# A change to a kernel

A Trainium2 kernel in raw Bass. Each change is traced through the code before it is run; then its result is given, and at the end why.

## The inputs

From the reference program:

~~~python
D_MODEL = 1024
BATCH = 1
SEQ = 512
DEPTH = 1
MEM_LEN = 256
FOX_HEADS = 8
FOX_HEAD_DIM = 64
DSA_HEADS = 8
DSA_HEAD_DIM = 64
IDX_HEADS = 8
IDX_DIM = 64
MEM_HEADS = 4
MEM_HEAD_DIM = 128
BRANCH_WIDTH = 512
N_BRANCHES = 3
D_FF = 2816
ROPE_THETA = 10000.0
Q_BLOCK = 128
TOPK_MAX = 256
EPS = 1e-6
SPLIT_SIZES = (
    BRANCH_WIDTH, BRANCH_WIDTH, BRANCH_WIDTH,
    FOX_HEADS,
    BRANCH_WIDTH, DSA_HEAD_DIM, DSA_HEAD_DIM,
    IDX_HEADS * IDX_DIM, IDX_DIM, IDX_HEADS,
    BRANCH_WIDTH,
    N_BRANCHES * D_MODEL,
)
SPLIT_POINTS = tuple(int(v) for v in np.cumsum(SPLIT_SIZES)[:-1])
D_IN = int(sum(SPLIT_SIZES))
D_MIX = D_MODEL
C_CONV = D_MIX // 2
C_POOL = D_MIX - C_CONV
CONV_HEADS = 8
CONV_WIDTH = 31
POOL_WINDOWS = (2, 4, 8, 16)
N_POOL_GROUPS = len(POOL_WINDOWS)
POOL_GROUP = C_POOL // N_POOL_GROUPS
D_IN_2 = 2 * C_CONV + C_POOL
D_FF_2 = ((8 * D_MODEL // 3 + 255) // 256) * 256
RMS_EPS = 1e-6
LN_EPS = 1e-5
_drawn_inputs = setup_inputs
def setup_inputs(seed=0):
    out = dict(first_inputs(seed))
    for name, value in second_inputs(seed + 1).items():
        if name != "x":
            out[name + "_2"] = value
    return out
def setup_inputs(seed=0):
    import zlib
    import numpy as np
    out = dict(_drawn_inputs(seed))
    spreads = {}
    factors = {'ffn1_norm': 4.72,
     'mix_norm': 4.511,
     'mem_norm': 8.0,
     'fox_q_norm': 8.0,
     'fox_k_norm': 8.0,
     'dsa_q_norm': 8.0,
     'dsa_k_norm': 8.0,
     'mem_q_norm': 8.0,
     'mem_k_norm': 8.0,
     'ffn2_norm': 6.614,
     'b_in_2': 38.186,
     'b_dw_2': 20.163,
     'ln_g_2': 84.683,
     'ln_b_2': 200.0,
     'g_mix_2': 8.0,
     's_pool_2': 8.0,
     'g_ffn_2': 8.0}
    for name, (base, spread) in spreads.items():
        noise = np.random.default_rng([zlib.crc32(name.encode()), seed]).standard_normal(out[name].shape)
        drawn = base * np.exp(spread * noise) if base else spread * noise
        out[name] = __import__('jax').numpy.asarray(drawn.astype(out[name].dtype))
    for name, factor in factors.items():
        out[name] = (out[name] * factor).astype(out[name].dtype)
    return out
~~~

## The kernel

This version passes the check below. Parts that the changes do not touch are left out, as marked.

~~~python
from contextlib import ExitStack
import numpy as np
import concourse.bass as bass
from concourse import mybir
ALU = mybir.AluOpType
ACT = mybir.ActivationFunctionType
F32 = mybir.dt.float32
F32R = mybir.dt.float32r
BF16 = mybir.dt.bfloat16
I32 = mybir.dt.int32
P = 128
D = 1024
S = 512
MEM = 256
DK = D // P
# ... lines 16 to 18 left out
HD = 64
MHEADS = 4
FF = 2816
FC = FF // P
QB = S // P
TOPK = min(256, S // 4)
TAPS = 31
# ... lines 26 to 35 left out
RING = 4
LEAD = 2
FIRST = ((0, slice(0, 2 * P)), (0, slice(2 * P, 4 * P)), (1, slice(0, 4 * P)), (0, slice(4 * P, 8 * P)),
         (1, slice(4 * P, 8 * P)))
# ... lines 40 to 42 left out
IN_STEPS = (["ik"] + ["fq"] * 4 + ["fk"] * 4 + ["iq", "mq", "iq", "dq"] + ["fv", "km", "vm", "dq"] * 3
            + ["fv", "km", "vm", "dk", "mq", "iq", "mq", "mq", "iq"])
GATES = 3 * DK
# ... lines 46 to 52 stand in the diff
U_IN = U_DN1 + N_DN
U_BR = U_IN + N_IN
U_WO = U_BR + N_BR
U_GU2 = U_WO + N_WO
U_DN2 = U_GU2 + N_GU
# ... lines 58 to 106 left out
def build(nc, T):
    ctx = ExitStack()
    with ctx:
        base = [16512]
        def at(name, shape, dt, offset=None):
            size = int(np.prod(shape[1:])) * 4
            if offset is None:
                offset = base[0]
                base[0] += size + (-size) % 32
            return nc.alloc_sbuf_tensor_at(name, shape, dt, offset=offset)
        raw_at = base[0]
        raw = at("raw_weights", [P, RING, DK * P], F32)
        wl = at("weights_low", [P, RING, DK * P], F32R, raw_at)
        wh = at("weights_high", [P, RING, DK * P], F32R)
        h = at("residual", [P, DK, S], F32)
        x_at = base[0]
        xh = at("input_high", [P, DK, S], F32R)
        xl = at("input_low", [P, DK, S], F32R)
        big = base[0]
        base[0] += 2 * FC * S * 4
        K2 = S * 4
        hid_a = at("hidden_first", [P, 12, S], F32, x_at + 4 * K2)
        hid_b = at("hidden_rest", [P, FC - 12, S], F32, big + 12 * K2)
        hl_a = at("hidden_low_first", [P, 12, S], F32R, x_at + 4 * K2)
        hl_b = at("hidden_low_rest", [P, FC - 12, S], F32R, big + 12 * K2)
        hh_a = at("hidden_high_first", [P, 4, S], F32R, x_at)
# ... lines 133 to 140 stand in the diff
        fv = at("fox_v", [P, QB, BW], F32, big + 5 * K2)
        fk = at("fox_k", [P, 4, S], F32, big + 9 * K2)
# ... lines 143 to 169 left out
        ident = at("identity", [P, P], F32)
        ones = at("ones", [P, P], F32)
# ... lines 172 to 177 stand in the diff
        psum_a = at("pool_sum_a", [P, PADW + S], F32, base[0])
        km = at("mem_k", [P, 4, MEM], F32)
        psum_b = at("pool_sum_b", [P, PADW + S], F32, base[0])
# ... lines 181 to 185 left out
        mx8 = at("top8", [P, 8], F32)
        stat = at("softmax_stats", [P, 3, 4], F32)
# ... lines 188 to 196 stand in the diff
        def v(name, c=0):
            o = VEC_COLS[name][0] + c
# ... lines 199 to 217 left out
        bank = [ctx.enter_context(nc.psum_tensor(f"bank{i}", [P, S], F32)) for i in range(8)]
        sems = {}
        def sem(name):
            if name not in sems:
                sems[name] = ctx.enter_context(nc.semaphore(name))
            return sems[name]
        raw_loaded = [sem(f"raw_loaded{i}") for i in range(RING)]
        high_done, low_done, unit_done = sem("high_done"), sem("low_done"), sem("unit_done")
# ... lines 226 to 281 left out
        GAIN = {"ffn1": "ffn1_norm", "ffn2": "ffn2_norm", "ffn3": "g_ffn_2"}
        def hidden(f):
            return hid_a[:, f, :] if f < 12 else hid_b[:, f - 12, :]
# ... lines 285 to 288 left out
        def before(name, count):
            return ("g1", "g2", "g3").index(name) * count
        def halves_of(tile):
            return tile.rearrange("p (a n) -> p a n", n=HALF)
# ... lines 293 to 354 left out
        def _(pool):
            def low_part(u, i=None):
                pool.wait_ge(high_done, u + 1 if i is None else i * RING + (u + 1))
                pool.tensor_tensor(wl[:, u % RING, :], raw[:, u % RING, :], wh[:, u % RING, :].bitcast(F32),
                                   ALU.subtract).then_inc(low_done, 1)
# ... lines 360 to 369 left out
            def add_square(total, square):
                pool.tensor_tensor(total, total, square, ALU.add).then_inc(sem("squares_added"), 1)
                added_up[0] += 1
                pool.wait_ge(sem("squares_added"), added_up[0])
            def add_squares(name):
                for m in range(1, POOL_SQUARES):
                    pool.wait_ge(sem("input_square"), fed(name, m))
# ... lines 377 to 401 stand in the diff
            gate_up_lows("g1", DVE_LOWS, U_GU1)
            low_parts(U_DN1, U_IN + 2)
            add_squares("mix")
            pool.wait_ge(sem("squares_totalled"), totalled("mix"))
            for j in range(2, len(IN_STEPS) + 2):
# ... lines 407 to 412 left out
                if IN_STEPS[i] in NORM:
                    k, n = upto_step(IN_STEPS, NORM, i), tokens(IN_STEPS[i])
                    pool.wait_ge(sem("in_square_high"), k)
                    pool.tensor_tensor(sq_low[k % 2][:, 0:n], sq_in[k % 2][:, 0:n], sq_high[k % 2][:, 0:n].bitcast(F32),
                                       ALU.subtract).then_inc(sem("in_square_low"), 1)
            for g in range(GATES):
# ... lines 419 to 423 left out
                pool.tensor_tensor(gate_slot(g), gate_slot(g), rstd[:, :], ALU.mult).then_inc(sem("gates_scaled"), 1)
# ... lines 425 to 450 left out
        def _(pe):
            def products(out, u, k, rh, rl, start, stop):
# ... lines 453 to 456 left out
            def project(u, out, rh, rl, low_at, n=S, inside=None, behind=None, low=low_done):
                pe.wait_ge(low, low_at)
                for k in range(DK):
                    mm = products(out, u, k, rh[:, k, 0:n], rl[:, k, 0:n], k == 0, k == DK - 1)
                    if k == DK - 1:
                        mm.then_inc(unit_done, 1)
                    if k == behind:
                        inside()
# ... lines 465 to 500 left out
            def sums(name):
# ... lines 502 to 514 left out
            def gate_up(name, feed, u0):
                pair_start(feed, u0, bank[0][:, :], bank[1][:, :])
                if feed == "ffn1":
                    project(u0 + 2, bank[2][:, :], xh, xl, len(FIRST) + 1, inside=lambda: sums(feed), behind=DK - 1,
                            low=sem("first_low"))
                    project(u0 + 3, bank[3][:, :], xh, xl, len(FIRST) + 2, inside=lambda: spread_factor(feed), behind=2,
                            low=sem("first_low"))
                else:
# ... lines 523 to 566 stand in the diff
                        spread_unit(u0 + 4 + c, hh_b[:, bass.ds(i * 4 + c, 1), :].rearrange("p a n -> p (a n)"),
                                    hl_a[:, bass.ds(i * 4 + (c + 4), 1), :].rearrange("p a n -> p (a n)"), i * 4 + (u0 + c + 5))
                for f in range(12, FC - 2):
                    pe.wait_ge(sem("ff_split"), before(name, FC) + f + 1)
                    spread_unit(u0 + f, hidden_high(f), hidden_low(f), u0 + f + 1)
                pe.wait_ge(sem("ff_split"), before(name, FC) + FC)
# ... lines 573 to 587 left out
            def stepped(fill):
                n_steps = len(IN_STEPS)
                for j in range(2, n_steps + FLUSH):
                    if j == 2:
                        pair_start("mix", U_IN, proj[0][:, :], proj[1][:, :])
                    if j < n_steps:
# ... lines 594 to 599 left out
                        project(U_IN + j, proj[j % 3][:, 0:n], rh, rl, U_IN + j + 1, n,
                                    inside=lambda: spread_factor("mix") if j == 2 else head_sums(j - 2),
                                    behind=1 if j == 2 or late_sums(j - 2) else None)
# ... lines 603 to 898 left out
        def _(act):
            def high(u, i=None):
                wait, trip = (lambda c: c) if i is None else (lambda c: i * 4 + c), u // RING + 1
                act.wait_ge(raw_loaded[u % RING], 16 * trip if i is None else i * 16 + 16 * trip)
                if u >= RING or i is not None:
                    act.wait_ge(unit_done, wait(u - RING + 1))
                act.copy(wh[:, u % RING, :], raw[:, u % RING, :]).then_inc(high_done, 1)
            def after(u, i=None):
                if u + LEAD < UNITS:
                    high(u + LEAD, i=i)
# ... lines 909 to 916 left out
            def feed_root(name, src, n=QB, count=D, bias=0):
                act.wait_ge(sem("norm_sum"), nth(name))
                act.activation(root[:, 0, 0:n], src[:, 0:n], ACT.Sqrt, bias=eps[:, bias:bias + 1], scale=1.0 / count
                               ).then_inc(sem("norm_root"), 1)
# ... lines 921 to 932 left out
            def stepped():
                n_steps = len(IN_STEPS)
                for j in range(n_steps + FLUSH):
# ... lines 936 to 953 left out
                    if 0 <= i < n_steps and IN_STEPS[i] in NORM:
# ... lines 955 to 957 left out
                        act.activation(norm_banks[k % 2][:, 0:n], norm_banks[k % 2][:, 0:n], ACT.Sqrt, bias=eps[:, 0:1],
                                       scale=float(heads(kind)) / P).then_inc(sem("in_rooted"), 1)
# ... lines 960 to 979 left out
                    if 0 <= i < n_steps and IN_STEPS[i] in ROPE:
# ... lines 981 to 987 left out
                        for to in range(0, HD if kind in ("dk", "ik") else P, half):
                            of = to + (half if to % HD == 0 else -half)
# ... lines 990 to 994 left out
                    for t, step in ((ki, 0), (kd, IN_STEPS.index("dk"))):
                        if j == step + 4:
                            act.wait_ge(sem("in_roped"), upto_step(IN_STEPS, ROPE, step))
                            act.dma_start(t[HD:P, :], t[0:HD, :]).then_inc(sem("shared_keys"), 16)
            def gate_up(name, feed_name, u0):
                def silu(c, at):
                    act.wait_ge(sem("ff_gate"), before(name, FC) + at)
# ... lines 1002 to 1054 stand in the diff
            def rotary_tables():
                act.wait_ge(sem("angles"), 1)
                act.activation(turns[:, :], ang[:, :], ACT.Abs).then_inc(sem("act_own"), 1)
                act.activation(sin[:, :], ang[:, :], ACT.Sin).then_inc(sem("sine"), 1)
                act.wait_ge(sem("act_own"), 1)
                act.activation(cos[:, :], turns[:, :], ACT.Sin, bias=eps[:, 2:3], scale=-1.0
                               ).then_inc(sem("sine"), 1)
            def down(name, u0, loads=(), between=None):
                for f in range(FC - 2):
                    after(u0 + f)
                    if f == 0:
                        act.wait_ge(unit_done, u0)
# ... lines 1067 to 1070 left out
                for dst, src, name in loads:
                    act.dma_start(dst, T[src]).then_inc(sem(name), 16)
# ... lines 1073 to 1185 left out
            def stack(c):
                act.wait_ge(sem("glu_done"), c + 1)
                for b in range(STACK // 2, STACK):
                    for s in range(STACK):
                        act.dma_start(stacked_part(c, b, s), glu_part(c, b)).then_inc(sem(f"stacked_high{c}"), 16)
# ... lines 1191 to 1260 left out
        def _(dve):
            owned = [0]
            def own(ins):
                owned[0] += 1
                ins.then_inc(sem("dve_own"), 1)
                dve.wait_ge(sem("dve_own"), owned[0])
            def low(name, gain, m):
# ... lines 1268 to 1293 left out
            def factor(name):
# ... lines 1295 to 1300 left out
                dve.tensor_copy(rstd[:, :], bank[5][:, :]).then_inc(sem(f"{name}_factor"), 1)
                dve.wait_ge(sem(f"{name}_factor"), 1)
            def feed(name, gain, gathered, u_last, share, parts=True, count=DK):
                for m in range(count):
                    if m < DK - 1:
                        dve.wait_ge(sem(f"{gathered}_gathered"), m + 1)
                    else:
                        dve.wait_ge(unit_done, u_last + 1)
# ... lines 1309 to 1315 left out
            def gate_up(name, feed_name, u0):
                def plain(c):
                    p = c % 2
                    dve.wait_ge(unit_done, u0 + 2 * c + 1)
                    dve.tensor_tensor(tiles[p][:, :], bank[2 * p][:, :], rstd[:, :], ALU.mult
                                      ).then_inc(sem("ff_gate"), 1)
# ... lines 1322 to 1410 stand in the diff
                    dve.tensor_tensor(hidden_low(f), hidden(f), hidden_high(f).bitcast(F32), ALU.subtract
                                      ).then_inc(sem("ff_split"), 1)
            def stepped():
                n_steps = len(IN_STEPS)
                for j in range(n_steps + FLUSH):
                    if j - MEM_STEP == 12:
                        inverse("mem", MEM // P)
                    if j < n_steps:
# ... lines 1419 to 1424 left out
                        dve.wait_ge(unit_done, U_IN + j + 1)
# ... lines 1426 to 1429 left out
                    if 0 <= i < n_steps and IN_STEPS[i] in TURN:
# ... lines 1431 to 1433 left out
                        src = bank[4 + k % 2][:, 0:n].rearrange("p (b f) -> p b f", f=P)
                        if kind in ("fv", "vm"):
                            dst = fv if kind == "fv" else vm
# ... lines 1437 to 1439 left out
                        else:
                            for b in range(QB):
                                ins = dve.tensor_tensor(forget[:, 0, b, :], src[:, b, 0:HEADS],
# ... lines 1443 to 1448 left out
                    if 0 <= i < n_steps and IN_STEPS[i] in NORM:
# ... lines 1450 to 1453 left out
                        gain = ({"f": "fox_", "d": "dsa_", "m": "mem_", "k": "mem_"}[kind[0]]
# ... lines 1455 to 1605 left out
            for m in range(DK):
# ... lines 1607 to 1611 left out
                for n in range(3):
                    ins = dve.tensor_tensor(tiles[n][:, :], bank[3 * (m % 2) + n][:, :], gate_slot(n * DK + m),
# ... lines 1614 to 1662 left out
            def taps():
                for c, count in DVE_TAPS.items():
                    for k in range(count):
# ... lines 1666 to 1668 left out
                        else:
                            ins = dve.scalar_tensor_tensor(out=conv[:, c, :] if k == count - 1 else total, in0=src,
# ... lines 1671 to 1742 left out
            def last_residual():
                dve.wait_ge(unit_done, UNITS)
# ... lines 1745 to 1759 left out
def column_units(w):
    n = w.shape[1] // P
    return w.reshape(DK, P, n, P).transpose(2, 1, 0, 3).reshape(n, P, DK * P)
def row_units(w):
    return w.reshape(-1, P, D)
# ... lines 1765 to 1771 stand in the diff
    return np.concatenate([pools.reshape(4, P, DK * P), row_units(w[:BW])])
def in_units(w, w_mem):
    sizes = (BW, BW, BW, HEADS, BW, HD, HD, BW, HD, HEADS, BW, 3 * D)
    fq, fk, fv, ff, dq, dk, dv, iq, ik, iw, mq, g = np.split(w, np.cumsum(sizes)[:-1], axis=1)
    pad = np.zeros((D, P - HD - 2 * HEADS), w.dtype)
    cols = {"ik": np.concatenate([ik, ff, iw, pad], axis=1), "dk": np.concatenate([dk, dv], axis=1),
# ... lines 1778 to 1854 left out
~~~

## The check

Each version is built for the chip and then run in the instruction-level simulator with its race detector on. The run must end, and the outputs must be finite and agree with the reference within bounds. A version can fail by a data race, a semaphore race, a deadlock, NaN or inf, wrong values, a read of memory that it has not written, or a refusal by the build. The simulator fills memory that was never written with NaN and refuses most reads of bytes that still belong to an earlier tile.

## Change 1, to the kernel above

~~~diff
--- before.py
+++ after.py
@@ -46,7 +46,7 @@
 PLAIN = 4
 MIXED = FC - PLAIN
 HALF = S // 2
-D_OF, E_OF, F_OF, G_OF, B21, B22, B11, B12 = range(8)
+ND_OF, E_OF, NF_OF, NG_OF, B21, B22, B11, B12 = range(8)
 N_GU, N_DN, N_IN, N_BR, N_WO, N_IN2, N_WO2 = 2 * FC, FC, len(IN_STEPS) + GATES, 12, 8, 12, 8
 U_GU1 = 0
 U_DN1 = U_GU1 + N_GU
@@ -133,8 +133,6 @@
         hh_b = at("hidden_high_mid", [P, 14, S], F32R, big + 22 * K2)
         hh_c = at("hidden_high_end", [P, 4, S], F32R, big + 39 * K2)
         xmix = [at(f"input_mixed{k}", [P, 7, S], F32R, big + o * K2) for k, o in enumerate((0, 22, 29, 36))]
-        sums = [at(f"weight_sum{e}", [P, S], F32, big + (7 + e) * K2) for e in range(3)]
-        sum_l = [at(f"weight_sum_low{e}", [P, S], F32R, big + (7 + e) * K2) for e in range(3)]
         sum_h = [at(f"weight_sum_high{e}", [P, S], F32R, big + o * K2) for e, o in enumerate((10, 11, 43))]
         fq = at("fox_q", [P, 4, S], F32, big)
         kd = at("dsa_k", [P, S], F32, big + 4 * K2)
@@ -172,6 +170,7 @@
         bd = at("ones_by_head", [P, P], F32)
         cmask = at("causal_mask", [P, S], F32)
         rstd = at("token_factor", [P, S], F32)
+        cos_at = base[0]
         sig = at("glu_gate", [P, 2, S], F32, base[0])
         cos = at("rope_cos", [P, S], F32)
         sin = at("rope_sin", [P, S], F32)
@@ -188,9 +187,13 @@
         root = at("token_root", [P, 2, QB], F32)
         t_at = base[0]
         tiles = [at(f"tile{i}", [P, S], F32) for i in range(9)]
-        xsum = [at("input_sums0", [P, 8, HALF], F32, big + 12 * K2), at("input_sums1", [P, 8, HALF], F32, t_at + 4 * K2)]
-        work = at("pair_work", [P, 2, 4, HALF], F32, t_at + 2 * K2)
-        sixth = at("pair_sixth", [P, 2, HALF], F32, t_at + 6 * K2)
+        xsum = [at("input_sums0", [P, 8, HALF], F32, big + 12 * K2), at("input_sums1", [P, 8, HALF], F32, t_at + 4 * K2),
+                at("input_sums2", [P, 8, HALF], F32, cos_at)]
+        copies = at("product_copies", [P, 2, 3, HALF], F32, t_at + 4 * K2)
+        sums = [at(f"weight_sum{e}", [P, S], F32, o) for e, o in enumerate((*(big + (7 + e) * K2 for e in range(3)), cos_at + 5 * K2))]
+        sum_l = [at(f"weight_sum_low{e}", [P, S], F32R, o)
+                 for e, o in enumerate((*(big + (7 + e) * K2 for e in range(3)), cos_at + 5 * K2))]
+        quarter_low = at("quarter_low", [P, S], F32R, cos_at + 4 * K2)
         ident_h = at("identity_half", [P, P], BF16)
         mask_h = at("causal_mask_half", [P, P], BF16, big + 28 * K2 + 1536)
         assert base[0] <= 229368, base[0]
@@ -377,25 +380,40 @@
                     add_square(tiles[0][:, :], tiles[m][:, :])
             def mixed_input_low(name, k):
                 pool.wait_ge(sem("xmix_high"), before(name, 4) + k + 1)
-                pool.tensor_tensor(xmix[k][:, :, HALF:], xsum[k % 2][:, 0:7, :], xmix[k][:, :, 0:HALF].bitcast(F32),
-                                   ALU.subtract).then_inc(sem("xmix_low_first"), 1)
+                pool.tensor_tensor(xmix[k][:, :, HALF:], xsum[k][:, 0:7, :], xmix[k][:, :, 0:HALF].bitcast(F32),
+                                   ALU.subtract).then_inc(sem("xmix_low_pool"), 1)
             def gate_up_lows(name, first, u0):
+                def pair_low(q, i=None):
+                    def at(n, step):
+                        return n if i is None else i * step + n
+                    up, gate = u0 + 2 * (PLAIN + q), u0 + 2 * (PLAIN + q) + 1
+                    pool.wait_ge(sem("sum_low"), before(name, 72) + at(4 * q + 3, 8))
+                    pool.wait_ge(high_done, at(gate + 1, 4))
+                    for u in (up, gate):
+                        w = slice(S, 2 * S)
+                        pool.tensor_tensor(wl[:, u % RING, w], raw[:, u % RING, w], wh[:, u % RING, w].bitcast(F32),
+                                           ALU.subtract).then_inc(low_done, 1)
+                def next_quarter(q, i=None):
+                    def at(n, step):
+                        return n if i is None else i * step + n
+                    u = u0 + 2 * (PLAIN + q)
+                    pool.wait_ge(high_done, at(u + 1, 4))
+                    if q:
+                        pool.wait_ge(sem("copied"), before(name, 3 * MIXED) + at(3 * q - 2, 6))
+                    pool.tensor_tensor(quarter_low[:, :], raw[:, u % RING, 0:S], wh[:, u % RING, 0:S].bitcast(F32),
+                                       ALU.subtract).then_inc(sem("quarter_low"), 1)
                 for u in range(first, u0 + 2 * PLAIN):
                     low_part(u)
-                    if u in (u0 + 4, u0 + 5):
+                    if u in (u0 + 5, u0 + 6):
                         mixed_input_low(name, u - u0 - 4)
-                with pool.Fori(0, MIXED // 2) as i:
+                next_quarter(0)
+                with pool.Fori(0, MIXED // 2 - 1) as i:
                     for c in range(2):
-                        u = u0 + 2 * (PLAIN + c)
-                        for e in range(2):
-                            pool.wait_ge(sem("sum_high"), before(name, 54) + i * 6 + (3 * c + e + 1))
-                            pool.wait_ge(sem("sums"), before(name, 72) + i * 8 + (4 * c + 2 * e + 2))
-                            pool.tensor_tensor(sum_l[e][:, :], sums[e][:, :], sum_h[e][:, :].bitcast(F32), ALU.subtract
-                                               ).then_inc(sem("sum_low"), 1)
-                        pool.wait_ge(high_done, i * 4 + (u + 2))
-                        for s in (u % RING, (u + 1) % RING):
-                            pool.tensor_tensor(wl[:, s, :], raw[:, s, :], wh[:, s, :].bitcast(F32), ALU.subtract
-                                               ).then_inc(low_done, 1)
+                        pair_low(c, i)
+                        next_quarter(c + 1, i)
+                pair_low(MIXED - 2)
+                next_quarter(MIXED - 1)
+                pair_low(MIXED - 1)
             pool.wait_ge(sem("first_low"), len(FIRST) + DVE_LOWS - 2)
             pool.sem_inc(low_done, DVE_LOWS)
             pool.wait_ge(sem("squares_totalled"), DK - 1)
@@ -523,44 +541,65 @@
                     project(u0 + 2, bank[2][:, :], xh, xl, u0 + 3, inside=lambda: spread_factor(feed), behind=1)
                     project(u0 + 3, bank[3][:, :], xh, xl, u0 + 4)
                 for c in range(2, PLAIN):
-                    pe.wait_ge(sem("ff_banks"), before(name, FC) + c - 1)
+                    pe.wait_ge(sem("ff_banks"), before(name, PLAIN) + c - 1)
                     for g in range(2):
-                        u = u0 + 2 * c + g
-                        project(u, bank[2 * (c % 2) + g][:, :], xh, xl, u + 1)
-                pe.wait_ge(sem("xmix_low_first"), before(name, 2) + 2)
-                pe.wait_ge(sem("xmix_low_last"), before(name, 2) + 2)
-                with pe.Fori(0, MIXED // 2) as i:
+                        u, last = u0 + 2 * c + g, (c, g) == (PLAIN - 1, 1)
+                        project(u, bank[2 * (c % 2) + g][:, :], xh, xl, u + 1, behind=4 if last else None,
+                                inside=lambda: first_product(name, u0 + 2 * PLAIN))
+                with pe.Fori(0, MIXED // 2 - 1) as i:
                     for c in range(2):
-                        pe.wait_ge(sem("ff_banks"), before(name, FC) + i * 2 + (c + PLAIN - 1))
-                        mixed_pair(name, i, c, u0 + 2 * (PLAIN + c))
-            def mixed_product(out, high, low, of):
+                        mixed_pair(name, c, u0 + 2 * (PLAIN + c), i)
+                mixed_pair(name, MIXED - 2, u0 + N_GU - 4)
+                mixed_pair(name, MIXED - 1, u0 + N_GU - 2)
+            def mixed_product(out, high, low, of, first=True):
                 for k in range(4):
                     w = slice(k * P, (k + 1) * P)
-                    pe.matmul(out, high[:, w], xmix[k][:, of, 0:HALF], start=k == 0, stop=False)
-                    pe.matmul(out, low[:, w], xmix[k][:, of, 0:HALF], start=False, stop=False)
-                    mm = pe.matmul(out, high[:, w], xmix[k][:, of, HALF:], start=False, stop=k == 3)
+                    pe.matmul(out, high[:, w], xmix[k][:, of, 0:HALF], start=first and k == 0, stop=False,
+                              skip_group_check=not first)
+                    pe.matmul(out, low[:, w], xmix[k][:, of, 0:HALF], start=False, stop=False, skip_group_check=not first)
+                    mm = pe.matmul(out, high[:, w], xmix[k][:, of, HALF:], start=False, stop=k == 3,
+                                   skip_group_check=not first)
                 return mm
-            def mixed_pair(name, i, c, u):
-                gate, up, b = u % RING, (u + 1) % RING, 4 - 4 * c
+            def first_product(name, up):
+                pe.wait_ge(sem("xmix_low_pool"), before(name, 2) + 2)
+                pe.wait_ge(sem("xmix_low"), before(name, 2) + 2)
+                pe.wait_ge(sem("ff_hidden"), before(name, FC) + PLAIN - 1)
+                pe.wait_ge(sem("quarter_low"), before(name, MIXED) + 1)
+                mixed_product(bank[0][:, 0:HALF], wh[:, up % RING, 0:S], quarter_low, B11).then_inc(sem("products"), 1)
+            def mixed_pair(name, p, u, i=None):
+                def at(n, step):
+                    return n if i is None else i * (2 * step) + n
+                up, gate, b = u % RING, (u + 1) % RING, 2 * (p % 2)
                 first, second = slice(0, HALF), slice(HALF, S)
-                pe.wait_ge(sem("sum_low"), before(name, 36) + i * 4 + (2 * c + 1))
-                mixed_product(bank[b + 1][:, first], sum_h[0], sum_l[0], G_OF).then_inc(sem("sums_read"), 1)
-                pe.wait_ge(sem("sum_low"), before(name, 36) + i * 4 + (2 * c + 2))
-                mixed_product(bank[b][:, second], sum_h[1], sum_l[1], E_OF).then_inc(sem("sums_read"), 1)
-                pe.wait_ge(sem("last_sum_low"), before(name, 18) + i * 2 + (c + 1))
-                mixed_product(bank[b + 2][:, second], sum_h[2], sum_l[2], B22).then_inc(sem("sums_read"), 1)
-                pe.wait_ge(low_done, i * 4 + (u + 1))
-                mixed_product(bank[b + 1][:, second], wh[:, gate, 0:S], wl[:, gate, 0:S], D_OF)
-                mixed_product(bank[b + 2][:, first], wh[:, gate, S:2 * S], wl[:, gate, S:2 * S], F_OF).then_inc(unit_done, 1)
-                pe.wait_ge(low_done, i * 4 + (u + 2))
-                mixed_product(bank[b][:, first], wh[:, up, 0:S], wl[:, up, 0:S], B11).then_inc(sem("six"), 1)
-                mixed_product(bank[b + 3][:, first], wh[:, up, S:2 * S], wl[:, up, S:2 * S], B21).then_inc(unit_done, 1)
+                chain, other, single = bank[b][:, first], bank[b + 1][:, second], bank[4][:, first]
+                low_at, copied_at = before(name, 72), before(name, 3 * MIXED)
+                pe.wait_ge(sem("sum_low"), at(low_at + 4 * p + 1, 4))
+                pe.wait_ge(sem("copied"), at(copied_at + 3 * p + 1, 3))
+                mixed_product(chain, sum_h[1], sum_l[1], E_OF, first=False).then_inc(sem("products"), 1)
+                pe.wait_ge(sem("sum_low"), at(low_at + 4 * p + 2, 4))
+                mixed_product(other, sum_h[0], sum_l[0], NG_OF).then_inc(sem("products"), 1)
+                pe.wait_ge(low_done, at(u + 1, 2))
+                mixed_product(single, wh[:, up, S:2 * S], wl[:, up, S:2 * S], B21).then_inc(unit_done, 1)
+                pe.wait_ge(sem("sum_low"), at(low_at + 4 * p + 3, 4))
+                pe.wait_ge(sem("copied"), at(copied_at + 3 * p + 2, 3))
+                mixed_product(chain, wh[:, gate, 0:S], wl[:, gate, 0:S], ND_OF, first=False
+                              ).then_inc(sem("products"), 1)
+                if i is not None or p < MIXED - 1:
+                    pe.wait_ge(sem("quarter_low"), at(before(name, MIXED) + p + 2, 1))
+                    pe.wait_ge(sem("ff_hidden"), at(before(name, FC) + PLAIN + p, 1))
+                    mixed_product(bank[2 - b][:, first], wh[:, (u + 2) % RING, 0:S], quarter_low, B11
+                                  ).then_inc(sem("products"), 1)
+                pe.wait_ge(sem("sum_low"), at(low_at + 4 * p + 4, 4))
+                pe.wait_ge(sem("copied"), at(copied_at + 3 * p + 3, 3))
+                mixed_product(other, sum_h[2], sum_l[2 + p % 2], B22, first=False).then_inc(sem("products"), 1)
+                pe.wait_ge(low_done, at(u + 2, 2))
+                pe.wait_ge(sem("ff_gate"), at(before(name, FC) + PLAIN + p + 1, 1))
+                mixed_product(chain, wh[:, gate, S:2 * S], wl[:, gate, S:2 * S], NF_OF, first=False).then_inc(unit_done, 1)
             def down(name, u0):
-                pe.wait_ge(sem("ff_banks"), before(name, FC) + FC - 1)
                 for f in range(4):
                     pe.wait_ge(sem("ff_split"), before(name, FC) + f + 1)
                     spread_unit(u0 + f, hidden_high(f), hidden_low(f), u0 + f + 1,
-                                first=(4, 5, 6, 7, 0, 1, 2, 3) if f == 0 else (), held=(0, "ff_banks", before(name, FC) + FC))
+                                first=(4, 5, 6, 7, 0, 1, 2, 3) if f == 0 else (), held=(0, "ff_hidden", before(name, FC) + FC))
                 with pe.Fori(0, 2) as i:
                     for c in range(4):
                         pe.wait_ge(sem("ff_split"), before(name, FC) + i * 4 + (c + 5))
@@ -1002,53 +1041,73 @@
                     act.activation(tiles[c][:, :], tiles[c][:, :], ACT.Silu).then_inc(sem("ff_silu"), 1)
                 def mixed_input(k):
                     act.wait_ge(sem("xmix_made"), before(name, 4) + k + 1)
-                    act.copy(xmix[k][:, :, 0:HALF], xsum[k % 2][:, 0:7, :]).then_inc(sem("xmix_high"), 1)
-                def take_sixth(c, at):
-                    act.wait_ge(sem("six"), before(name, 18) + at)
-                    act.copy(sixth[:, c, :], bank[4 - 4 * c][:, 0:HALF]).then_inc(sem("sixth_out"), 1)
-                def sum_highs(q, i=None):
+                    act.copy(xmix[k][:, :, 0:HALF], xsum[k % 3][:, 0:7, :]).then_inc(sem("xmix_high"), 1)
+                def copy_product(dst, src, at):
+                    act.wait_ge(sem("products"), before(name, 5 * MIXED) + at)
+                    act.copy(dst, src).then_inc(sem("copied"), 1)
+                def sum_high(dst, src, at):
+                    act.wait_ge(sem("sums"), before(name, 72) + at)
+                    act.copy(dst, src).then_inc(sem("sum_high"), 1)
+                def silu_pair(p, i=None):
                     def at(n, step):
-                        return n if i is None else i * step + n
-                    u = u0 + 2 * (PLAIN + q)
-                    act.wait_ge(sem("sums"), before(name, 72) + at(4 * q + 1, 8))
-                    act.copy(sum_h[0][:, :], sums[0][:, :]).then_inc(sem("sum_high"), 1)
-                    high(u + 1, i=i)
-                    act.wait_ge(sem("sums"), before(name, 72) + at(4 * q + 2, 8))
-                    act.copy(sum_h[1][:, :], sums[1][:, :]).then_inc(sem("sum_high"), 1)
-                    act.wait_ge(sem("sums"), before(name, 72) + at(4 * q + 3, 8))
+                        return n if i is None else i * (2 * step) + n
+                    b = bank[2 * (p % 2)]
+                    act.wait_ge(unit_done, at(u0 + 2 * (PLAIN + p) + 2, 2))
+                    act.wait_ge(sem("ff_gate"), at(before(name, FC) + PLAIN + p + 1, 1))
+                    act.activation(b[:, :], b[:, :], ACT.Silu, scale=-1.0).then_inc(sem("ff_silu"), 1)
+                def frame(p, i=None):
+                    def at(n, step):
+                        return n if i is None else i * (2 * step) + n
+                    u, c, b = u0 + 2 * (PLAIN + p) + 2, p % 2, 2 * (p % 2)
+                    more = i is not None or p < MIXED - 1
+                    gate = (u + 1) % RING
                     high(u, i=i)
-                    act.wait_ge(sem("sums"), before(name, 72) + at(4 * q + 4, 8))
-                    act.copy(sum_h[2][:, :], sums[2][:, :]).then_inc(sem("sum_high"), 1)
-                for c in range(PLAIN):
-                    if c == 2 or (u0 and c < 2):
-                        after(u0 + 2 * c)
-                    if c == 0:
-                        feed_root(feed_name, bank[4])
-                        if u0:
-                            after(u0 + 1)
-                    silu(c % 2, c + 1)
-                    if c == 2 or (u0 and c == 1):
-                        after(u0 + 2 * c + 1)
-                    if c == 0:
-                        mixed_input(0)
-                        mixed_input(1)
-                    elif c < 3:
-                        mixed_input(c + 1)
-                    if c == 2:
-                        sum_highs(0)
-                sum_highs(1)
+                    if p >= 0:
+                        copy_product(copies[:, c, 1, :], bank[b][:, 0:HALF], at(5 * p + 2, 5))
+                        copy_product(copies[:, c, 2, :], bank[b + 1][:, HALF:S], at(5 * p + 3, 5))
+                    if more:
+                        act.wait_ge(raw_loaded[gate], at(16 * ((u + 1) // RING + 1), 8))
+                        act.wait_ge(unit_done, at(u + 1 - RING + 1, 2))
+                        act.copy(wh[:, gate, S:2 * S], raw[:, gate, S:2 * S]).then_inc(high_done, 1)
+                        sum_high(sum_h[0][:, :], sums[0][:, :], at(4 * p + 5, 4))
+                        sum_high(sum_h[1][:, :], sums[1][:, :], at(4 * p + 6, 4))
+                        sum_high(wh[:, gate, 0:S], raw[:, gate, 0:S], at(4 * p + 7, 4))
+                        if p >= 0:
+                            copy_product(copies[:, 1 - c, 0, :], bank[2 - b][:, 0:HALF], at(5 * p + 5, 5))
+                            act.wait_ge(sem("products"), before(name, 5 * MIXED) + at(5 * p + 6, 5))
+                        sum_high(sum_h[2][:, :], sums[2 + (p + 1) % 2][:, :], at(4 * p + 8, 4))
+                    else:
+                        high(u + 1)
+                if u0:
+                    after(u0)
+                feed_root(feed_name, bank[4])
+                if u0:
+                    after(u0 + 1)
+                mixed_input(0)
+                silu(0, 1)
+                if u0:
+                    after(u0 + 2)
+                    after(u0 + 3)
+                mixed_input(1)
+                mixed_input(2)
+                silu(1, 2)
+                after(u0 + 4)
+                after(u0 + 5)
+                mixed_input(3)
+                silu(0, 3)
+                frame(-1)
+                copy_product(copies[:, 0, 0, :], bank[0][:, 0:HALF], 1)
+                silu(1, 4)
                 with act.Fori(0, MIXED // 2 - 1) as i:
                     for c in range(2):
-                        take_sixth(c, i * 2 + (c + 1))
-                        silu(c, i * 2 + (PLAIN + c + 1))
-                        sum_highs(c + 2, i)
-                for c in range(2):
-                    take_sixth(c, MIXED - 1 + c)
-                    silu(c, FC - 1 + c)
-                    high(u0 + N_GU + c)
-                    if c == 0:
-                        for f in range(4):
-                            hidden_split(name, f)
+                        frame(c, i)
+                        silu_pair(c, i)
+                frame(MIXED - 2)
+                silu_pair(MIXED - 2)
+                frame(MIXED - 1)
+                for f in range(4):
+                    hidden_split(name, f)
+                silu_pair(MIXED - 1)
             def hidden_split(name, f):
                 act.wait_ge(sem("ff_hidden"), before(name, FC) + (PLAIN + f + 1 if f < MIXED else f - MIXED + 1))
                 act.copy(hidden_high(f), hidden(f)).then_inc(sem("ff_high"), 1)
@@ -1322,89 +1381,112 @@
                     dve.wait_ge(unit_done, u0 + 2 * c + 2)
                     dve.tensor_tensor(tiles[2 + p][:, :], bank[2 * p + 1][:, :], rstd[:, :], ALU.mult
                                       ).then_inc(sem("ff_banks"), 1)
+                def plain_hidden(c):
+                    p = c % 2
                     dve.wait_ge(sem("ff_silu"), before(name, FC) + c + 1)
-                    dve.wait_ge(sem("ff_banks"), before(name, FC) + c + 1)
+                    dve.wait_ge(sem("ff_banks"), before(name, PLAIN) + c + 1)
                     dve.tensor_tensor(hidden(MIXED + c), tiles[2 + p][:, :], tiles[p][:, :], ALU.mult
                                       ).then_inc(sem("ff_hidden"), 1)
                 def mixed_input(k):
-                    t, gain = xsum[k % 2], GAIN[feed_name]
-                    if k >= 2:
-                        dve.wait_ge(sem("xmix_low_first"), before(name, 2) + k - 1)
+                    t, gain, factors = xsum[k % 3], GAIN[feed_name], halves_of(bank[5][:, :])
+                    if k >= 3:
+                        dve.wait_ge(sem("xmix_low"), before(name, 2) + k - 2)
                     own(dve.scalar_tensor_tensor(out=t[:, B11:B12 + 1, :], in0=halves_of(h[:, k, :]), scalar=v(gain, k),
-                                                 in1=halves_of(rstd[:, :]), op0=ALU.mult, op1=ALU.mult))
+                                                 in1=factors, op0=ALU.mult, op1=ALU.mult))
                     own(dve.scalar_tensor_tensor(out=t[:, B21:B22 + 1, :], in0=halves_of(h[:, k + 4, :]), scalar=v(gain, k + 4),
-                                                 in1=halves_of(rstd[:, :]), op0=ALU.mult, op1=ALU.mult))
-                    own(dve.tensor_tensor(t[:, D_OF:G_OF + 1:G_OF - D_OF, :], t[:, B12:B12 + 1, :].to_broadcast([P, 2, HALF]),
-                                          t[:, B22:B11 + 1, :], ALU.subtract))
-                    own(dve.tensor_tensor(t[:, E_OF, :], t[:, D_OF, :], t[:, B11, :], ALU.subtract))
-                    dve.tensor_tensor(t[:, F_OF, :], t[:, B21, :], t[:, E_OF, :], ALU.add).then_inc(sem("xmix_made"), 1)
+                                                 in1=factors, op0=ALU.mult, op1=ALU.mult))
+                    own(dve.tensor_tensor(t[:, ND_OF:NG_OF + 1:NG_OF - ND_OF, :], t[:, B22:B11 + 1, :],
+                                          t[:, B12:B12 + 1, :].to_broadcast([P, 2, HALF]), ALU.subtract))
+                    own(dve.scalar_tensor_tensor(out=t[:, E_OF, :], in0=t[:, ND_OF, :], scalar=-1.0, in1=t[:, B11, :],
+                                                 op0=ALU.mult, op1=ALU.subtract))
+                    dve.scalar_tensor_tensor(out=t[:, NF_OF, :], in0=t[:, B21, :], scalar=-1.0, in1=t[:, E_OF, :],
+                                             op0=ALU.mult, op1=ALU.subtract).then_inc(sem("xmix_made"), 1)
                 def mixed_input_low(k):
                     dve.wait_ge(sem("xmix_high"), before(name, 4) + k + 1)
-                    dve.tensor_tensor(xmix[k][:, :, HALF:], xsum[k % 2][:, 0:7, :], xmix[k][:, :, 0:HALF].bitcast(F32),
-                                      ALU.subtract).then_inc(sem("xmix_low_last"), 1)
-                def weight_sums(q, i=None):
+                    dve.tensor_tensor(xmix[k][:, :, HALF:], xsum[k % 3][:, 0:7, :], xmix[k][:, :, 0:HALF].bitcast(F32),
+                                      ALU.subtract).then_inc(sem("xmix_low"), 1)
+                def finish(p, out, i=None):
                     def at(n, step):
-                        return n if i is None else i * step + n
-                    u = u0 + 2 * (PLAIN + q)
-                    gate, up = raw[:, u % RING, :], raw[:, (u + 1) % RING, :]
-                    dve.wait_ge(raw_loaded[u % RING], at(16 * (u // RING + 1), 16))
-                    if q:
-                        dve.wait_ge(sem("sums_read"), before(name, 54) + at(3 * q - 2, 6))
-                    dve.tensor_tensor(sums[0][:, :], gate[:, 0:S], gate[:, S:2 * S], ALU.add).then_inc(sem("sums"), 1)
-                    dve.wait_ge(raw_loaded[(u + 1) % RING], at(16 * ((u + 1) // RING + 1), 16))
-                    if q:
-                        dve.wait_ge(sem("sums_read"), before(name, 54) + at(3 * q - 1, 6))
-                    dve.wait_ge(sem("sums"), before(name, 72) + at(4 * q + 1, 8))
-                    dve.tensor_tensor(sums[1][:, :], sums[0][:, :], up[:, 0:S], ALU.add).then_inc(sem("sums"), 1)
-                    dve.tensor_tensor(gate[:, 0:S], gate[:, 0:S], up[:, 0:S], ALU.add).then_inc(sem("sums"), 1)
-                    if q:
-                        dve.wait_ge(sem("sums_read"), before(name, 54) + at(3 * q, 6))
-                    dve.wait_ge(sem("sums"), before(name, 72) + at(4 * q + 2, 8))
-                    dve.tensor_tensor(sums[2][:, :], sums[1][:, :], up[:, S:2 * S], ALU.add).then_inc(sem("sums"), 1)
-                    dve.wait_ge(sem("sum_high"), before(name, 54) + at(3 * q + 3, 6))
-                    dve.tensor_tensor(sum_l[2][:, :], sums[2][:, :], sum_h[2][:, :].bitcast(F32), ALU.subtract
-                                      ).then_inc(sem("last_sum_low"), 1)
-                def combine(p, out, i=None):
+                        return n if i is None else i * (2 * step) + n
+                    dve.wait_ge(sem("ff_silu"), at(before(name, FC) + PLAIN + p + 1, 1))
+                    dve.wait_ge(sem("ff_up"), at(before(name, MIXED) + p + 1, 1))
+                    dve.tensor_tensor(out, bank[2 * (p % 2)][:, :], tiles[p % 2][:, :], ALU.mult
+                                      ).then_inc(sem("ff_hidden"), 1)
+                def frame(p, i=None):
                     def at(n, step):
-                        return n if i is None else i * step + n
-                    c = p % 2
-                    b, w, gate = 4 - 4 * c, work[:, c, :, :], halves_of(tiles[c][:, :])
-                    dve.wait_ge(sem("sixth_out"), before(name, 18) + at(p + 1, 2))
-                    dve.tensor_tensor(w[:, 2, :], sixth[:, c, :], bank[b][:, HALF:S], ALU.add).then_inc(sem("partial"), 1)
-                    dve.wait_ge(sem("partial"), before(name, 36) + at(2 * p + 1, 4))
-                    dve.tensor_tensor(w[:, 1:4:2, :], w[:, 2:3, :].to_broadcast([P, 2, HALF]), halves_of(bank[b + 1][:, :]),
-                                      ALU.subtract).then_inc(sem("partial"), 1)
-                    dve.wait_ge(sem("partial"), before(name, 36) + at(2 * p + 2, 4))
-                    dve.tensor_tensor(gate[:, 0, :], bank[b + 2][:, 0:HALF], w[:, 3, :], ALU.subtract)
-                    dve.tensor_tensor(gate[:, 1, :], bank[b + 1][:, 0:HALF], w[:, 3, :], ALU.subtract
-                                      ).then_inc(sem("ff_gate"), 1)
-                    dve.tensor_tensor(w[:, 1, :], w[:, 1, :], bank[b + 2][:, HALF:S], ALU.add)
-                    dve.wait_ge(unit_done, at(u0 + 2 * (PLAIN + p) + 2, 4))
-                    dve.tensor_tensor(w[:, 0, :], sixth[:, c, :], bank[b + 3][:, 0:HALF], ALU.add).then_inc(sem("ff_banks"), 1)
-                    dve.wait_ge(sem("ff_silu"), before(name, FC) + at(PLAIN + p + 1, 2))
-                    dve.wait_ge(sem("ff_banks"), before(name, FC) + at(PLAIN + p + 1, 2))
-                    dve.tensor_tensor(out, gate, w[:, 0:2, :], ALU.mult).then_inc(sem("ff_hidden"), 1)
+                        return n if i is None else i * (2 * step) + n
+                    def sum_at(n):
+                        return at(before(name, 72) + n, 4)
+                    c, b, u = p % 2, 2 * (p % 2), u0 + 2 * (PLAIN + p) + 2
+                    more, now = i is not None or p < MIXED - 1, p >= 0
+                    up, gate, up_out = raw[:, u % RING, :], raw[:, (u + 1) % RING, :], tiles[c]
+                    s4, low4 = sums[2 + (p + 1) % 2], sum_l[2 + (p + 1) % 2]
+                    products, copied = before(name, 5 * MIXED), before(name, 3 * MIXED)
+                    if more:
+                        dve.wait_ge(raw_loaded[u % RING], at(16 * (u // RING + 1), 8))
+                        dve.wait_ge(raw_loaded[(u + 1) % RING], at(16 * ((u + 1) // RING + 1), 8))
+                        if now:
+                            dve.wait_ge(sem("products"), at(products + 5 * p + 3, 5))
+                        dve.tensor_tensor(sums[0][:, :], gate[:, 0:S], gate[:, S:2 * S], ALU.add).then_inc(sem("sums"), 1)
+                        dve.wait_ge(sem("sums"), sum_at(4 * p + 5))
+                        dve.tensor_tensor(sums[1][:, :], sums[0][:, :], up[:, 0:S], ALU.add).then_inc(sem("sums"), 1)
+                    if now:
+                        dve.wait_ge(unit_done, at(u0 + 2 * (PLAIN + p) + 1, 2))
+                        dve.wait_ge(sem("copied"), at(copied + 3 * p + 1, 3))
+                        dve.tensor_tensor(up_out[:, 0:HALF], bank[4][:, 0:HALF], copies[:, c, 0, :], ALU.add)
+                    if more:
+                        dve.tensor_tensor(gate[:, 0:S], gate[:, 0:S], up[:, 0:S], ALU.add).then_inc(sem("sums"), 1)
+                    if now:
+                        dve.wait_ge(sem("products"), at(products + 5 * p + 4, 5))
+                        dve.wait_ge(sem("copied"), at(copied + 3 * p + 3, 3))
+                        dve.tensor_tensor(bank[b][:, HALF:S], bank[b][:, 0:HALF], copies[:, c, 2, :], ALU.add
+                                          ).then_inc(sem("ff_gate"), 1)
+                    if more:
+                        dve.wait_ge(sem("sums"), sum_at(4 * p + 6))
+                        dve.tensor_tensor(s4[:, :], sums[1][:, :], up[:, S:2 * S], ALU.add).then_inc(sem("sums"), 1)
+                        dve.wait_ge(sem("sum_high"), sum_at(4 * p + 6))
+                        dve.tensor_tensor(sum_l[1][:, :], sums[1][:, :], sum_h[1][:, :].bitcast(F32), ALU.subtract
+                                          ).then_inc(sem("sum_low"), 1)
+                        dve.tensor_tensor(sum_l[0][:, :], sums[0][:, :], sum_h[0][:, :].bitcast(F32), ALU.subtract
+                                          ).then_inc(sem("sum_low"), 1)
+                        dve.wait_ge(sem("sum_high"), sum_at(4 * p + 7))
+                        dve.tensor_tensor(wl[:, (u + 1) % RING, 0:S], gate[:, 0:S], wh[:, (u + 1) % RING, 0:S].bitcast(F32),
+                                          ALU.subtract).then_inc(sem("sum_low"), 1)
+                    if now:
+                        dve.wait_ge(sem("products"), at(products + 5 * p + (6 if more else 5), 5))
+                    if now:
+                        dve.tensor_tensor(up_out[:, HALF:S], bank[b + 1][:, HALF:S], copies[:, c, 1, :], ALU.add
+                                          ).then_inc(sem("ff_up"), 1)
+                    if more:
+                        dve.wait_ge(sem("sum_high"), sum_at(4 * p + 8))
+                        dve.tensor_tensor(low4[:, :], s4[:, :], sum_h[2][:, :].bitcast(F32), ALU.subtract
+                                          ).then_inc(sem("sum_low"), 1)
+                mixed_input(0)
                 plain(0)
-                mixed_input(0)
                 mixed_input(1)
+                plain_hidden(0)
+                mixed_input(2)
+                mixed_input_low(0)
                 plain(1)
-                mixed_input(2)
-                mixed_input_low(2)
                 mixed_input(3)
+                plain_hidden(1)
+                mixed_input_low(3)
                 plain(2)
-                mixed_input_low(3)
-                weight_sums(0)
+                plain_hidden(2)
+                frame(-1)
                 plain(3)
-                weight_sums(1)
+                plain_hidden(3)
                 for first, end, t in ((0, 6, hid_a), (6, MIXED // 2 - 1, hid_b)):
                     with dve.Fori(first, end) as i:
                         for c in range(2):
                             f = bass.ds(i * 2 + (c - 2 * first), 1)
-                            combine(c, t[:, f, :].rearrange("p a (b n) -> p (a b) n", n=HALF), i)
-                            weight_sums(c + 2, i)
-                combine(MIXED - 2, halves_of(hidden(MIXED - 2)))
+                            frame(c, i)
+                            finish(c, t[:, f, :].rearrange("p a n -> p (a n)"), i)
+                frame(MIXED - 2)
+                finish(MIXED - 2, hidden(MIXED - 2))
+                frame(MIXED - 1)
                 split_hidden(name, 0, 4)
-                combine(MIXED - 1, halves_of(hidden(MIXED - 1)))
+                finish(MIXED - 1, hidden(MIXED - 1))
             def split_hidden(name, first, end):
                 for f in range(first, end):
                     dve.wait_ge(sem("ff_high"), before(name, FC) + f + 1)
@@ -1765,7 +1847,8 @@
 def gate_up_units(gate, up):
     order = [*range(MIXED, FC), *range(MIXED)]
     g, u = column_units(gate)[order], column_units(up)[order]
-    return np.stack([g, u], axis=1).reshape(-1, P, DK * P)
+    plain = np.stack([g[:PLAIN], u[:PLAIN]], axis=1)
+    return np.concatenate([plain, np.stack([u[PLAIN:], g[PLAIN:]], axis=1)]).reshape(-1, P, DK * P)
 def mixed_units(w):
     b = w.reshape(DK, P, DK, P).transpose(0, 2, 1, 3)
     pools = np.stack([b[k, m] for k, m in POOL_HALF]).reshape(4, DK, P, P).transpose(0, 2, 1, 3)
~~~

### Trace

1. The hunks, in order.
- Constants: `D_OF, F_OF, G_OF` become negated `ND_OF, NF_OF, NG_OF`.
- Allocation: `xsum` gains a third buffer at `cos_at`. `copies` sits on tiles 4 to 6. `sums`/`sum_l` gain a fourth at `cos_at + 5 * K2`. `quarter_low` is at `cos_at + 4 * K2`. `work` and `sixth` go.
- Pool: `pair_low` and `next_quarter`; semaphores `sum_low`, `copied`, `quarter_low`, `xmix_low_pool`.
- PE: chained products in banks 0 to 4; semaphore `products`.
- ACT: `frame`, `silu_pair`, `copy_product`.
- DVE: `frame`, `finish`, and a reordered opening.
- Host: mixed units become up, gate.

2. Counts, with MIXED = 18 and PLAIN = 4. `sums`, `sum_high` and `sum_low` each rise 4 per frame with `more`, over frames -1 to 16: 72, matching `before(name, 72)`. `products` is 1 + 17·5 + 4 = 90 = 5·18. `copied` is 1 + 17·3 + 2 = 54 = 3·18. `quarter_low` is 1 + 16 + 1 = 18. `ff_gate`, `ff_silu` and `ff_hidden` reach 22. `ff_banks` now reaches 4, and its printed waits use `before(name, PLAIN)`. `down` moves to `ff_hidden`. Each new counter is raised by one engine. The bases hold.

3. Arithmetic. The old result was w2 = B11 + E, w3 = w2 - D, gate0 = F - w3, gate1 = G - w3, up1 = w2 - G + B22, up0 = B11 + B21. Now `t[:, B22:B11 + 1, :]` minus B12 gives ND = B22 - B12 and NG = B11 - B12. E = -ND - B11 = B12 - B22 - B11, as before, and NF = -B21 - E = -F. The chain holds w2, copied to `copies[.., 1, :]`; plus ND it is w3. Adding `copies[.., 2, :]` (-G) gives -gate1; plus NF gives -gate0. `ACT.Silu, scale=-1.0` restores the sign. `other` is -G + B22, and with w2 it is up1. Weight halves agree with the old ones, now with up at u and gate at u + 1, as `np.stack([u[PLAIN:], g[PLAIN:]], axis=1)` supplies. Values close.

4. PSUM accumulation. Does a later start clear a live chain? B11 starts bank b, NG starts bank b + 1, B21 starts bank 4, and each is the only group in its bank. The Trainium skill's PSUM page says that a start clears written bits over the whole bank and that VectorE writes change none. So DVE's write to `bank[b][:, HALF:S]` leaves the first-half bits set, and NF with `first=False` adds. `skip_group_check=not first` goes with resumed groups.

5. Bank conflicts, pair p. ACT copies bank b after `products` 5p+2; ND waits `copied` 3p+2. DVE reads and writes bank b after 5p+4; NF waits `ff_gate`. `silu_pair` waits the gate's `unit_done`, and `finish` waits `ff_silu`. For bank b + 1, ACT's copy precedes B22 through `copied` 3p+3, and DVE reads after 5p+6 (5p+5 in the last pair, where no next B11 is counted). The next B11 into `bank[2 - b]` waits `ff_hidden` PLAIN + p, which is `finish(p - 1)`. At p = 0 this is 4: `plain_hidden(3)`, hence banks 2 and 3 are read. `first_product` waits 3, so banks 0 and 1 are read. Bank 4 at pair p + 1 follows waits on `sum_low` values issued after DVE's bank 4 add in frame p. All ordered.

6. In-place lows. `wl` lies at `raw_at`, over `raw`. Can a low destroy a raw half still needed? Up 0:S goes to `quarter_low`, not in place, so DVE can still form `sums[1]` and gate + up. `pair_low` overwrites only S:2S, after `sum_low` 4q+3; in DVE order that follows the s4 sum's read of up S:2S and `sums[0]`'s read of gate S:2S. It also waits `high_done` for the gate. Gate 0:S is overwritten by DVE after `sum_high` 4p+7, the ACT copy of it. Closed.

7. Reuse. `sums[0]` at frame p waits 5p+3, after E and NG read `sum_l[1]` and `sum_l[0]`; ACT's `sum_h[0]` and `sum_h[1]` follow through `sums`. `sum_h[2]` is rewritten after 5p+6. `sums[2 + (p + 1) % 2]` was read last by pair p - 1, finishing at 5p+1. `quarter_low` for q waits `copied` 3q-2, the copy of pair q-1's B11. `copies[1 - c, 0]` is refilled after the next B11, itself behind `finish(p - 1)`; `copies[c, 1]` and `copies[c, 2]` follow `finish(p - 2)` by the same chain. The up slot's `unit_done` comes after its low, its sums and its earlier B11, so a reload keyed on `unit_done` finds all readers finished.

8. Loop steps. One trip is two pairs, four units, one ring turn. ACT's and DVE's `at(16 * ..., 8)` steps 16, `at(..., 2)` steps 4 and `at(5 * p, 5)` steps 10. At i = 3, c = 1, p is 7: `products` 5·1 + 4 + 30 = 39 = 5·7 + 4. Pool's undoubled steps 8, 4 and 6 agree. The ranges give pairs 0 to 15, then 16 and 17 written out. DVE's split 0 to 6 and 6 to 8 gives hidden 0 to 11 and 12 to 15.

9. Deadlock at the opening. `first_product`, inside unit u0+7, wants `ff_hidden` 3 and `quarter_low` 1. DVE does `plain_hidden(2)` before `frame(-1)`; ACT does `silu(0, 3)` before it. `next_quarter(0)` wants the high of u0+8, made at the head of ACT's `frame(-1)`, which needs `unit_done` u0+5. DVE's `plain(3)` needs u0+7, behind `first_product`, but nothing that product needs is behind `plain(3)`. ACT's `copy_product` before `silu(1, 4)` needs only products 1. `mixed_input(3)` wants `xmix_low` 1, given by `mixed_input_low(0)` earlier. Pool's lows of inputs 1 and 2 need highs made before ACT's `after(u0 + 4)`. No cycle.

10. Deadlock in a middle frame. ACT copies 5p+2 and 5p+3, then needs sums 4p+5 to 4p+7. DVE supplies these after products 5p+3, `copied` 3p+1 and the B21 `unit_done`. B21 needs `pair_low(p)`, fed by frame p-1. The next B11 needs `next_quarter(p + 1)`: the high at the head of frame p and `copied` 3p+1. B22 needs `sum_low` 4p+4 from the previous frame. DVE's wait at 5p+6 needs ACT's third copy, already made. At the end ACT splits hidden 0 to 3 after `frame(17)`, and DVE splits before the last `finish`; neither needs the last silu.

11. Space and first writes. `copies` takes 6144 bytes over `xsum[1]` (tiles 4 to 7). Its first write follows `products` 1, which waited both low counters, so `xsum[1]` is finished with. `xsum[2]` ends at `cos_at + 4 * K2`, where `quarter_low` starts. `cos`, `sin` and `km` make up those 4 K2. Besides `psum_b`, what lies in the next two, and when `rotary_tables` runs, is in lines left out; nothing printed shows a live value there during a gate/up phase.

12. `factors` reads `bank[5]` directly. The copy to `rstd` leaves it intact, and no printed gate/up product writes bank 5 now. `down` starts with bank 4 but waits `ff_split` 1, after DVE's last bank 4 read; `held` keeps banks 0 to 3 back until the last `finish`. `scalar_tensor_tensor` has one PSUM tensor input, as the PSUM page requires.

13. Forecast. No printed line fails. The riskiest new access is the in-place low over `raw` for a pair, closed by `pool.wait_ge(sem("sum_low"), before(name, 72) + at(4 * q + 3, 8))`. The remaining doubt is the unseen contents and timing of the `cos_at` region and any unseen use of a removed semaphore. A pass is expected.

Verdict before the run: it passes the check (chance of passing: 77 in 100).

### Result

The version passed the check. It also gave the right result on a Trainium2 chip.

## Why change 1 passed

A near version failed with a data race:

~~~text
PsumBankConflict: PSUM bank conflict (core 0): Activation READ(bank1) and the earlier PE WRITE(bank1) both use PSUM bank 1, partitions 0-31, and nothing orders them: the earlier instruction is PE instruction #255 and engine Activation is only synchronized with PE instructions through #243.
Prior Instruction I-1349 :  PE Matmult out=[dt.float32@bank1_set:[[512, 128], [1, 256]]] in=[dt.float32r@input_mixed3_65_set+2304:[[3584, 128], [1, 256]], dt.float32r@weights_high_51_set+896:[[4096, 128], [1, 128]]] start_tensor_calc=False stop_tensor_calc=True tile_size=(128, 128) tile_position=(0, 0)  update:S[unit_done]++1
[cut]
~~~

From that version to this one:

~~~diff
--- before.py
+++ after.py
@@ -572,5 +572,5 @@
                 up, gate, b = u % RING, (u + 1) % RING, 2 * (p % 2)
                 first, second = slice(0, HALF), slice(HALF, S)
-                chain, other, single = bank[b][:, first], bank[b + 1][:, second], bank[b + 1][:, first]
+                chain, other, single = bank[b][:, first], bank[b + 1][:, second], bank[4][:, first]
                 low_at, copied_at = before(name, 72), before(name, 3 * MIXED)
                 pe.wait_ge(sem("sum_low"), at(low_at + 4 * p + 1, 4))
@@ -1434,5 +1434,5 @@
                         dve.wait_ge(unit_done, at(u0 + 2 * (PLAIN + p) + 1, 2))
                         dve.wait_ge(sem("copied"), at(copied + 3 * p + 1, 3))
-                        dve.tensor_tensor(up_out[:, 0:HALF], bank[b + 1][:, 0:HALF], copies[:, c, 0, :], ALU.add)
+                        dve.tensor_tensor(up_out[:, 0:HALF], bank[4][:, 0:HALF], copies[:, c, 0, :], ALU.add)
                     if more:
                         dve.tensor_tensor(gate[:, 0:S], gate[:, 0:S], up[:, 0:S], ALU.add).then_inc(sem("sums"), 1)
~~~

The tightest place is PSUM bank `b + 1`. PE puts the NG product in its second half, and ACT copies it with `copy_product(copies[:, c, 2, :], bank[b + 1][:, HALF:S], ...)`, which waits only for `products` 5p+3, the end of NG. PE must not write that bank again until the copy is done.

Here `single` is `bank[4][:, first]`, so the next bank `b + 1` write is B22, behind `pe.wait_ge(sem("copied"), at(copied_at + 3 * p + 3, 3))`. Bank 4 is safe too: E of pair p+1 waits `sum_low` 4p+5, raised after DVE's bank 4 add.

The near version had `single` in `bank[b + 1][:, first]`. Its B21 waits only `low_done`, which implies no copy. The message fits pair 0: input offset 2304 = 4·512 + 256 is `B21` in the low half, weight offset 896 = 512 + 3·128 is ring slot 0, and `unit_done` is that product's increment. Each product is 12 matmuls, so B21 ends at #255 and NG at #243, exactly how far ACT is synchronized. The ACT read is the copy above: it waits `products` 3, the end of NG, and no other printed line of ACT's `gate_up` reads bank 1.

Rule: the message and the Trainium skill's PSUM page agree that two engines may not use one bank and quadrant unordered, even in disjoint columns.

The trace in hindsight. The forecast was right. Step 5 decided it: "ACT's copy precedes B22 through `copied` 3p+3", with bank 4 reuse ordered by later `sum_low` values. The near version differs only in the bank of `single`, which puts a write of bank `b + 1` ahead of that `copied` wait. The counts 72, 90, 54 and 18, the trip value 39, and the 6144 and 8192 byte extents recount correctly.

Step 13 named the in-place low as the riskiest access, whereas the near version failed at the placement of `single`; the reasons in step 5 cover it. Step 11 left what else lies in the two tiles after `km`, and the time of `rotary_tables`, to left-out lines; the pass settles that doubt for this run, as it does step 13's doubt about unseen uses of removed semaphores.

To carry over. When products are packed into halves of PSUM banks while another engine copies one half out, check that the next matmul into either half of that bank is ordered after the copy, by the copy's own semaphore or by a later increment that implies it; a wait for its operands may imply no copy.
